# A change to a kernel

A Trainium2 kernel in Tile. Each change is traced through the code before it is run; then its result is given, and at the end why.

## The inputs

From the reference program:

~~~python
D_MODEL = 1024
BATCH = 1
SEQ = 512
DEPTH = 2
DEC_BATCH = 8
DEC_SEQ = 4
PAST_LEN = 4096
PAGE_SIZE = 128
N_BRANCH = 4
MIX_W = D_MODEL // N_BRANCH
POOL_WINDOWS = (2, 4, 8, 16)
POOL_GROUPS = len(POOL_WINDOWS)
POOL_GW = MIX_W // POOL_GROUPS
POOL_PAST = max(POOL_WINDOWS) - 1
RET_HEADS = 4
RET_DK = MIX_W // RET_HEADS
RET_DV = MIX_W // RET_HEADS
RET_CHUNK = 128
ROPE_BASE = 10000.0
SC_WIDTH = 3
RWKV_HEADS = 4
RWKV_HD = MIX_W // RWKV_HEADS
LORA_W = 64
LORA_A = 64
LORA_G = 128
RWKV_COLS = 3 * MIX_W + LORA_W + LORA_A + LORA_G
D_FF = 2816
FFN_WIDTH = 3
NORM_EPS = 1e-6
GN_EPS = 1e-6
RWKV_LN_EPS = 64e-5
L2_EPS = 1e-12
COL_POOL = 0
COL_RET = COL_POOL + MIX_W
COL_SC = COL_RET + 4 * MIX_W
COL_RWKV = COL_SC + 3 * MIX_W
COL_GATE = COL_RWKV + RWKV_COLS
IN_COLS = COL_GATE + N_BRANCH * D_MODEL
kernel_name = 'hybrid_pool_ret_sconv_rwkv7_step'
~~~

The reference program's inputs, by name, type and shape:

~~~text
x_prompt: float32 [1, 512, 1024]
x_sample: float32 [8, 4, 1024]
c_prompt: float32 [1, 1024]
c_sample: float32 [8, 1024]
state_pool: float32 [2, 8, 15, 256]
state_ret: float32 [2, 8, 4, 64, 64]
state_sconv: float32 [2, 8, 2, 256]
state_shift: float32 [2, 8, 1024]
state_wkv: float32 [2, 8, 4, 64, 64]
state_ffn: float32 [2, 8, 2, 5632]
w_ada: float32 [2, 1024, 6144]
b_ada: float32 [2, 6144]
norm1_g: float32 [2, 1024]
norm2_g: float32 [2, 1024]
w_in: float32 [2, 1024, 7168]
pool_w: float32 [2, 4, 64, 64]
pool_scale: float32 [2, 256]
sc_w: float32 [2, 3, 256]
rw_mu: float32 [2, 1024]
rw_w0: float32 [2, 256]
rw_w_lora: float32 [2, 64, 256]
rw_a0: float32 [2, 256]
rw_a_lora: float32 [2, 64, 256]
rw_g_lora: float32 [2, 128, 256]
rw_k_k: float32 [2, 256]
rw_k_a: float32 [2, 256]
rw_r_k: float32 [2, 4, 64]
rw_ln_g: float32 [2, 256]
rw_ln_b: float32 [2, 256]
w_br: float32 [2, 4, 256, 1024]
w_out: float32 [2, 1024, 1024]
w_up: float32 [2, 1024, 5632]
ffn_w: float32 [2, 3, 5632]
w_down: float32 [2, 2816, 1024]
final_g: float32 [1024]
~~~

## The kernel

This version passes the check below. Parts that the changes do not touch are left out, as marked.

~~~python
import math
from contextlib import ExitStack
import numpy as np
import concourse.bass as bass
import concourse.tile as tile
from concourse import mybir
from concourse._compat import with_exitstack
F32 = mybir.dt.float32
F32R = mybir.dt.float32r
AF = mybir.ActivationFunctionType
ALU = mybir.AluOpType
MUL, ADD, SUB, MAX = ALU.mult, ALU.add, ALU.subtract, ALU.max
D = 1024
SEQ = 512
NB = 8
DT = 4
TOK = SEQ + NB * DT
HALF = TOK // 2
PAST_LEN = 4096
D_FF = 2816
NU = 138
D_G, D_S, D_P = 15, 15, 15
KAPPA = -math.exp(-0.5)
RW_UNITS = [22, 23, 18, 19, 16, 17, 20, 21]
SC_UNITS = [10, 14, 12, 11, 15, 13]
PO_UNITS = [0, 1]
RET_UNITS = [2, 4, 6, 8, 3, 5, 7, 9]
FFN_PARTS = [(0, 8), (8, 12), (12, 16), (16, 22)]
C_IDENT, C_ONES, C_BONES, C_TRI, C_TRS, C_MSK, C_MSS, C_RETM, C_RETS, C_MST, C_BM, C_INVC, C_INVW, C_G512, C_G4, C_STK = (
    0, 128, 256, 416, 544, 576, 640, 704, 832, 864, 896, 904, 934, 936, 938, 384)
NCST = 940
P_G1, P_G2, P_BADA, P_PSC, P_SCW, P_MU, P_A0, P_KK, P_KA, P_RK, P_LNG, P_LNB, P_FFW, P_FG = (
    0, 8, 16, 64, 66, 72, 80, 82, 84, 86, 88, 90, 92, 224)
NPAR = 232
@with_exitstack
def tile_hybrid_step(ctx: ExitStack, tc: tile.TileContext, io: dict):
    nc = tc.nc
    V, S, G, PE = nc.vector, nc.scalar, nc.gpsimd, nc.tensor
    L = io["wst"].shape[0]
    cnt = [0]
    def nm(s):
        cnt[0] += 1
        return f"{s}_{cnt[0]}"
    base = ctx.enter_context(tc.tile_pool(name="base", bufs=1))
    parp = ctx.enter_context(tc.tile_pool(name="parp", bufs=2))
    t4p = ctx.enter_context(tc.tile_pool(name="t4p", bufs=14))
    zrp = ctx.enter_context(tc.tile_pool(name="zrp", bufs=10))
    zsp = ctx.enter_context(tc.tile_pool(name="zsp", bufs=5))
    wp = ctx.enter_context(tc.tile_pool(name="wp", bufs=4))
    drp = ctx.enter_context(tc.tile_pool(name="drp", bufs=2, space=bass.MemoryType.DRAM))
    psd = ctx.enter_context(tc.tile_pool(name="psd", bufs=3, space=bass.MemoryType.PSUM))
    psm = ctx.enter_context(tc.tile_pool(name="psm", bufs=5, space=bass.MemoryType.PSUM))
    def T4(dt=F32, w=(4, TOK)):
        return t4p.tile([128, *w], dt, tag="t4", name=nm("t4"))
    def ZR(n=562, dt=F32):
        return zrp.tile([128, n], dt, tag="zr", name=nm("zr"))
    def ZS(n):
        return zsp.tile([128, n], F32, tag="zs", name=nm("zs"))
    def PM():
        return psm.tile([128, 512], F32, tag="m", name=nm("pm"))
    def PD():
        return psd.tile([128, 512], F32, tag="d", name=nm("pd"))
    def smp(ap):
        return ap.rearrange("p (b t) -> p b t", t=DT)
    sc = base.tile([128, 8, 32], F32, name="sc")
    S.dma_start(sc, io["ct"])
    cst = base.tile([128, NCST], F32, name="cst")
    S.dma_start(cst[:, 0:C_TRI], io["cst"][:, 0:C_TRI])
    ident = cst[:, C_IDENT:C_IDENT + 128]
    ones = cst[:, C_ONES:C_ONES + 128]
    bones = cst[:, C_BONES:C_BONES + 128]
    eps = base.tile([128, 4], F32, name="eps")
    V.memset(eps[:, 3:4], 1e-6)
# ... lines 74 to 77 left out
    for l in range(L):
        pars.append(parp.tile([128, NPAR], F32, tag="par", name=nm("par")))
# ... lines 80 to 82 left out
    def extra_t4():
        t = T4(F32R, w=(2176,))
        return t[:, 0:1024], t[:, 1024:2048]
    order = [(l, u) for l in range(L) for u in range(NU)]
    wpos, held, subs, raw_q = [0], set(), {}, []
    def load_raw():
        l, u = order[wpos[0] + len(raw_q)]
        raw = wp.tile([128, 1024], F32, tag="raw", name=nm("raw"), bufs=3)
        nc.sync.dma_start(raw, io["wst"][l, u])
        raw_q.append((l, u, raw))
    def load_next(n=10):
        if not raw_q:
            load_raw()
        l, u, raw = raw_q.pop(0)
        wpos[0] += 1
        dst = extra_pools.get((l, u))
        if dst is None:
            hi = wp.tile([128, 1024], F32R, tag="whi", name=nm("whi"))
            lo = wp.tile([128, 1024], F32R, tag="wlo", name=nm("wlo"))
# ... lines 102 to 105 left out
        def sub():
            if subs.pop((l, u), None):
                (G if (l, u) in ((0, 1), (0, 2)) else V).tensor_tensor(out=lo, in0=raw, in1=hi, op=SUB)
        subs[(l, u)] = sub
        later(n, sub)
        wloaded[(l, u)] = (hi, lo)
    def fill():
        while wpos[0] < len(order):
            x = order[wpos[0]] in extra_pools
            if not x and len(held) == 4:
                break
            load_next()
            if x:
                break
    def done(l, u):
        held.discard((l, u))
        fill()
    def getw(l, u):
        while (l, u) not in wloaded:
            load_next()
        if (l, u) in subs:
            subs[(l, u)]()
        return wloaded[(l, u)]
    def mm3(ps, w, s, x, first, last):
        hi, lo = w
        a, b = hi[:, s * 128:(s + 1) * 128], lo[:, s * 128:(s + 1) * 128]
        xh, xl = x
        PE.matmul(ps, lhsT=a, rhs=xh, start=first, stop=False)
        PE.matmul(ps, lhsT=a, rhs=xl, start=False, stop=False)
        PE.matmul(ps, lhsT=b, rhs=xh, start=False, stop=last)
        nmm[0] += 3
        slot()
    nmm, gens, laters = [0], [], []
    def later(n, fn):
        laters.append((nmm[0] + n, fn))
    def flush(everything=True):
        while True:
            due = next((e for e in laters if everything or e[0] <= nmm[0]), None)
            if due is None:
                return
            laters.remove(due)
            due[1]()
    def spawn(g, after=0, slack=0, first=True):
        e = {"due": nmm[0] + abs(after), "pe": after >= 0, "g": g, "slack": slack, "tile": False, "first": first}
        gens.append(e)
        return e
    def step(e):
        with tc.high_priority() if e["first"] else ExitStack():
            d = next(e["g"], None)
        if d is None:
            gens.remove(e)
            return
        d, e["tile"], e["first"] = (*d, e["first"])[:3] if isinstance(d, tuple) else (d, False, e["first"])
        e["due"], e["pe"] = nmm[0] + abs(d), d >= 0
    def slot():
        flush(False)
        for e in [e for e in gens if not e["pe"] and nmm[0] >= e["due"]]:
            step(e)
        due = [e for e in gens if e["pe"] and nmm[0] >= e["due"]]
        urgent = [e for e in due if not e["slack"]]
        tiled = any(e["tile"] for e in urgent)
        for e in due:
            late = nmm[0] - e["due"]
            if tiled or late >= (1 if urgent else 4) * e["slack"]:
                step(e)
    def finish(e):
        flush()
        while e in gens:
            step(e)
            flush()
    HS = [(0, HALF), (HALF, TOK)]
    def unit(w, s0, xs, half):
        ps = PD()
        c0, c1 = HS[half]
        n = len(xs)
        for k, (xh, xl) in enumerate(xs):
            mm3(ps[:, :HALF], w, s0 + k, (xh[:, c0:c1], xl[:, c0:c1]), k == 0, k == n - 1)
        return ps
    sgc = ZR(256)
    S.activation(sgc, sc.rearrange("p k j -> p (k j)"), AF.Sigmoid)
    V.tensor_tensor(out=sc.rearrange("p k j -> p (k j)"), in0=sc.rearrange("p k j -> p (k j)"), in1=sgc, op=MUL)
    mods = [parp.tile([128, 48, 9], F32, tag="mod", name=nm("mod")) for _ in range(L)]
    scl = [parp.tile([128, 2, 8, 9], F32, tag="scl", name=nm("scl")) for _ in range(L)]
    def scales(l, secs, ks):
        m = mods[l].rearrange("p (s k) j -> p s k j", k=8)
        for i, (q, pg) in enumerate(((1, P_G1), (4, P_G2))):
            if q in secs:
                V.scalar_tensor_tensor(
                    out=scl[l][:, i, ks, :], in0=m[:, q, ks, :], scalar=1.0,
                    in1=pars[l][:, pg:pg + 8][:, ks].unsqueeze(2).broadcast_to([128, ks.stop - ks.start, 9]), op0=ADD, op1=MUL)
    def ada_first(k):
        ps = PM()
# ... lines 198 to 208 left out
        V.tensor_tensor(
            out=mods[0].rearrange("p (s k) j -> p s k j", k=8)[:, 0:2, k, :],
            in0=ps[:, 256:274].rearrange("p (s j) -> p s j", s=2),
            in1=pars[0][:, P_BADA:P_BADA + 16].rearrange("p (s k) -> p s k", k=8)[:, :, k:k + 1].broadcast_to([128, 2, 9]),
# ... lines 213 to 215 left out
    def ada(l, secs, ns, pair, load, gap):
        W = 256 * ns
        steps = [(q, k) for q in secs[::ns] for k in range(8)]
        nxt = [load(*x) for x in steps[:pair]]
        yield gap
        close = None
        for i in range(0, len(steps), pair):
            cur = nxt
            sec, k0 = steps[i]
            if k0 == 0:
                ps = PM()
            for k, raw in enumerate(cur, k0):
                for n in range(4):
                    PE.matmul(ps[32 * n:32 * n + 32, 0:W], lhsT=sc[:, k, :], rhs=raw[:, W * n:W * n + W],
                              start=(k == 0), stop=(k == 7))
            if close:
                close()
                close = None
            nxt = [load(*x) for x in steps[i + pair:i + 2 * pair]]
            if k0 + pair == 8:
                sb = ZR(W)
                S.copy(sb, ps[:, 0:W])
                def close(sec=sec, sb=sb):
                    pt = PM()
                    for q in range(2 * ns):
                        PE.transpose(pt[:, q * 128:(q + 1) * 128], sb[:, q * 128:(q + 1) * 128], ident)
                    V.tensor_tensor(
                        out=mods[l][:, 8 * sec:8 * sec + 8 * ns, :].rearrange("p (n q) j -> p n q j", q=2 * ns),
                        in0=pt[:, 0:W].rearrange("p (q n j) -> p n q j", q=2 * ns, n=4)[:, :, :, 0:9],
                        in1=pars[l][:, P_BADA + 8 * sec:P_BADA + 8 * sec + 8 * ns].rearrange("p (n q) -> p n q", q=2 * ns).unsqueeze(3)
                        .broadcast_to([128, 4, 2 * ns, 9]), op=ADD)
                    scales(l, range(sec, sec + ns), slice(0, 8))
            yield gap
        close()
    def ada_load(l, ns, wide):
        def f(sec, k):
            if wide:
                t = T4(w=(2176,))[:, 0:1024 * ns]
            else:
                t = wp.tile([128, 1024], F32, tag="raw", name=nm("raw"), bufs=3)
            nc.sync.dma_start(t.rearrange("p (s n) -> p s n", s=ns), io["wada"][l, sec:sec + ns, k].rearrange("s p n -> p s n"))
            return t
        return f
    def xk(xt, k):
        return xt[k // 4][:, k % 4, :]
    def sum_sq(acc, x, eng=V):
        sq = ZR(x.shape[1])
        S.activation(sq, x, AF.Square)
        if acc is None:
            return sq
        later(5, lambda: eng.tensor_tensor(out=acc, in0=acc, in1=sq, op=ADD))
        return acc
    def rstd_sqrt(acc):
        flush()
        ps = PM()
        PE.matmul(ps[:, 0:HALF], lhsT=ones, rhs=acc, start=True, stop=True)
        rs = ZR(HALF)
        S.activation(rs, ps[:, 0:HALF], AF.Sqrt, bias=EPS6)
        return rs
    def mod_prompt(u, k, half, sA, shA):
        npc = HALF if half == 0 else SEQ - HALF
        S.activation(u[:, :npc], u[:, :npc], AF.Identity, bias=shA[:, k, 0:1], scale=sA[:, k, 0:1])
    def mod_samples(u, k, half, sA, shA):
        if half == 1:
            us = smp(u[:, SEQ - HALF:HALF])
            V.tensor_tensor(out=us, in0=us, in1=sA[:, k, 1:9].unsqueeze(2).broadcast_to([128, NB, DT]), op=MUL)
            V.tensor_tensor(out=us, in0=us, in1=shA[:, k, 1:9].unsqueeze(2).broadcast_to([128, NB, DT]), op=ADD)
    def hilo_of(k, half, hh):
        c0, c1 = HS[half]
        return hh[k // 4][:, k % 4, c0:c1], hh[2 + k // 4][:, k % 4, c0:c1]
    def norm_half(xt, half, acc, sA, shA, hh):
        c0, c1 = HS[half]
        rs = rstd_sqrt(acc)
        yield -8
        V.reciprocal(rs, rs)
        yield -10
        us = {}
        for i in range(11):
            if i < 8:
                us[i] = ZR(HALF)
                V.tensor_tensor(out=us[i], in0=xk(xt, i)[:, c0:c1], in1=rs, op=MUL)
            if 0 <= i - 1 < 8:
                mod_samples(us[i - 1], i - 1, half, sA, shA)
                mod_prompt(us[i - 1], i - 1, half, sA, shA)
            if 0 <= i - 2 < 8:
                S.copy(hilo_of(i - 2, half, hh)[0], us[i - 2])
            if 0 <= i - 3:
                hi, lo = hilo_of(i - 3, half, hh)
                (V if half else G).tensor_tensor(out=lo, in0=us[i - 3], in1=hi, op=SUB)
            yield -9 if half == 0 else -6
    def norm_final(xt, half, acc):
        c0, c1 = HS[half]
        rs = rstd_sqrt(acc)
        V.reciprocal(rs, rs)
        yield -6
        for k in range(8):
            x = xk(xt, k)[:, c0:c1]
            if k % 4 == 3:
                S.activation(x, x, AF.Copy, scale=pars[0][:, P_FG + k:P_FG + k + 1])
                G.tensor_tensor(out=x, in0=x, in1=rs, op=MUL)
            else:
                V.scalar_tensor_tensor(out=x, in0=x, scalar=pars[0][:, P_FG + k:P_FG + k + 1], in1=rs, op0=MUL, op1=MUL)
            (nc.sync if k % 2 else S).dma_start(io["o_y"][:, k:k + 1, c0:c1], xt[k // 4][:, k % 4:k % 4 + 1, c0:c1])
            yield -6
    def both_halves(run, norm):
        ng = None
        for half in range(2):
            acc = None
            for m in range(8):
                acc = sum_sq(acc, run(m, half), G if half and m < 6 else V)
                fill()
            if ng:
                finish(ng)
            ng = spawn(norm(half, acc), 24, first=False)
        return ng
    def new_hh():
        return [T4(F32R) for _ in range(4)]
    def ops_of(hh):
        return [(hh[k // 4][:, k % 4, :], hh[2 + k // 4][:, k % 4, :]) for k in range(8)]
    def residual(xt, m, ps, half, gate):
        c0, c1 = HS[half]
        npc = HALF if half == 0 else SEQ - HALF
        x = xk(xt, m)
        with tc.high_priority():
            V.scalar_tensor_tensor(out=x[:, c0:c0 + npc], in0=ps[:, :npc], scalar=gate[:, m, 0:1], in1=x[:, c0:c0 + npc],
                                   op0=MUL, op1=ADD)
            if half == 1:
                t = ZS(32)
                V.tensor_tensor(out=smp(t), in0=smp(ps[:, npc:HALF]),
                                in1=gate[:, m, 1:9].unsqueeze(2).broadcast_to([128, NB, DT]), op=MUL)
        if half == 1:
            V.tensor_tensor(out=x[:, SEQ:TOK], in0=x[:, SEQ:TOK], in1=t, op=ADD)
        return x[:, c0:c1]
    def par_rows(par):
        return slice(64 * par, 64 * par + 64)
    def kv_rows(par):
        return slice(64, 128) if par == 0 else slice(0, 64)
    def b_rows(q, p):
        return slice(64 * (1 - q) + 32 * p, 64 * (1 - q) + 32 * p + 32)
    def k_rows(q, p):
        return b_rows(q, 1 - p)
    def a_cols(q):
        return slice(32 * q, 32 * q + 32)
    def r_cols(q):
        return a_cols(1 - q)
    def g_rows(q, p):
        return slice(64 * p + 32 * q, 64 * p + 32 * q + 32)
    def ln_bones(src_halves, n, scale, bias, out, floor=None):
        for c0, c1 in HS:
            ps = PM()
            PE.matmul(ps[:, :HALF], lhsT=bones, rhs=src_halves[:, c0:c1], start=True, stop=True)
            if floor is not None:
                V.tensor_scalar(out=out[:, c0:c1], in0=ps[:, :HALF], scalar1=floor, scalar2=None, op0=MAX)
                S.activation(out[:, c0:c1], out[:, c0:c1], AF.Ln, bias=ZERO)
            else:
                S.activation(out[:, c0:c1], ps[:, :HALF], AF.Ln, bias=bias, scale=scale)
    def exp_half(out):
        S.activation(out[:, 0:TOK], out[:, 0:TOK], AF.Exp, scale=-0.5)
    def split_hilo(src, hi, lo, n=6):
        S.copy(hi, src)
        later(n, lambda: V.tensor_tensor(out=lo, in0=src, in1=hi, op=SUB))
    def rwkv(l, za, zb, M, yD):
        par = pars[l]
# ... lines 379 to 387 left out
        for p in range(2):
            sq = ZR(TOK)
            S.activation(sq, za[:, 2 + p, :], AF.Square, scale=par[:, P_KK + p:P_KK + p + 1])
            sqs.append(sq)
        yield 36
        for T0 in (0, 2, 4):
# ... lines 394 to 408 left out
        for p in range(2):
            rs = ZR(TOK)
            ln_bones(sqs[p], TOK, None, None, rs, floor=1e-24)
            rss.append(rs)
        for rs in rss:
            exp_half(rs)
# ... lines 415 to 426 left out
        LG = [T4(w=(17, 2, 64)) for _ in range(2)]
        BK = T4(w=(17, 2, 64))
# ... lines 429 to 442 left out
        def products(T, e1):
# ... lines 444 to 447 left out
            E = e1[:, 0:2 * n].rearrange("p (q x) -> p q x", q=2)
# ... lines 449 to 478 left out
        for T in range(5):
# ... lines 480 to 508 left out
            if T == 3:
                scr1 = drp.tile([64, 32, 32], F32, tag="scr1", name=nm("scr1"))
# ... lines 511 to 519 left out
        for p in range(2):
            rk = ZR(TOK)
            V.tensor_tensor(out=rk, in0=zb[:, p, :], in1=za[:, 2 + p, :], op=MUL)
            rks.append(rk)
        yield 20
        psA2 = PM()
# ... lines 526 to 539 left out
        scr2 = drp.tile([64, 16, 2, 32], F32, tag="scr2", name=nm("scr2"))
        zaf = za.rearrange("p a b -> p (a b)")
        Nb = zaf[:, 0:1024].rearrange("p (s t) -> p s t", t=32)
        X = zaf[:, 1024:1536].rearrange("p (s t) -> p s t", t=32)
# ... lines 544 to 547 left out
        XT = T4(w=(17, 128))
# ... lines 549 to 562 left out
        def substitute(s):
            nq, m = s // 2 + 1, 31 - s
            V.tensor_tensor(out=tm[:, 0:nq, 0:m], in0=X[:, 0:nq, s:s + 1].broadcast_to([128, nq, m]),
                            in1=Nb[:, s:s + 1, s + 1:32].broadcast_to([128, nq, m]), op=MUL)
            V.tensor_tensor(out=X[:, 0:nq, s + 1:32], in0=X[:, 0:nq, s + 1:32], in1=tm[:, 0:nq, 0:m], op=ADD)
# ... lines 568 to 579 left out
        def values(t0):
            psV = PM()
            for p in range(2):
                PE.transpose(psV[:, 128 * p:128 * p + 128], zb[:, 2 + p, t0:t0 + 128], ident)
            vT = M["pool"].tile([128, 2, 2, 64], F32, tag="vt", name=nm("vt"), bufs=2)
            S.copy(vT.rearrange("r p q i -> r (p q i)"), psV[:, 0:256])
            return vT
        def newZ(blocks):
            Z = [M["pool"].tile([128, 2, 2, 64], F32, tag=f"z{q}", name=nm("z"), bufs=2) for q in range(2)]
            for q in range(2):
                for p in range(2):
                    G.memset(Z[q][b_rows(q, p), :, p, :], 0.0)
                    for c, (vT, j) in enumerate(blocks):
                        V.tensor_copy(Z[q][k_rows(q, p), c, p, :], vT[32 * j:32 * j + 32, p, q, :])
            return Z
        def g_out(psG):
            gs = M["pool"].tile([128, 64], F32, tag="gs", name=nm("gs"), bufs=2)
            for q in range(2):
                for p in range(2):
                    r = g_rows(q, p)
                    (V.tensor_copy if q else S.copy)(gs[r], psG[r, 128 * q + 64 * p:128 * q + 64 * p + 64])
            return gs
        def sa_of(ch, gs, Zc):
            psS = PM()
            PE.matmul(psS[:, 0:64], lhsT=XT[:, ch, :], rhs=gs, start=True, stop=True)
            for q in range(2):
                for p in range(2):
                    r = b_rows(q, p)
                    (V.tensor_copy if q else S.copy)(Zc[q][r, p, :], psS[r, 0:64])
        def cols(x):
            return x.rearrange("r p t -> r (p t)")
# ... lines 611 to 620 left out
        Z = newZ([(vT, 0), (vT, 1)])
# ... lines 622 to 627 left out
        for ch in range(16):
# ... lines 629 to 660 left out
            if ch < 15:
                Zt, cn = (Z, 1) if c % 2 == 0 else (Zn, 0)
                E = M["pool"].tile([128, 2, 64], F32, tag="pt", name=nm("pt"), bufs=2)
# ... lines 664 to 672 left out
            else:
                Pn = M["pool"].tile([128, 2, 64], F32, tag="pn", name=nm("pn"), bufs=1)
# ... lines 675 to 677 left out
            if c % 2:
                Z = Zn
# ... lines 680 to 758 left out
    def retention(l, p, rt, M, yB):
# ... lines 760 to 778 left out
        for ps in pss:
            sm = ZR(512)
            V.tensor_tensor(out=sm.rearrange("j (T i) -> j T i", T=4), in0=ps.rearrange("j (T i) -> j T i", T=4),
                            in1=cst[:, C_RETM:C_RETM + 128].unsqueeze(1).broadcast_to([128, 4, 128]), op=MUL)
            sms.append(sm)
        yield 46, True
        ps = PM()
# ... lines 786 to 844 left out
        S.activation(S0, S0, AF.Copy, scale=cst[:, C_G4 + p:C_G4 + p + 1])
# ... lines 846 to 853 left out
        if p == 0:
            yB.append(T4(F32R))
        split_hilo(o, yB[0][:, 2 * p, :], yB[0][:, 2 * p + 1, :])
    def retentions(l, rts, M, yB):
        while not (M.get("ret0") and M.get("scan_done")):
            yield -6
        yield 18, True
        yield from retention(l, 0, rts[0], M, yB)
        while not M.get("ret1"):
            yield -6
        yield 18, True
        yield from retention(l, 1, rts[1], M, yB)
    def pad_evac(fn, dst, ps, half, pad):
        with tc.high_priority():
            if half == 0:
                fn(dst[:, pad:pad + HALF], ps[:, :HALF], slice(0, HALF))
            else:
                n = SEQ - HALF
                fn(dst[:, pad + HALF:pad + SEQ], ps[:, :n], slice(HALF, SEQ))
                d = dst[:, pad + SEQ:pad + SEQ + NB * (pad + DT)].rearrange("p (b t) -> p b t", b=NB)
                fn(d[:, :, pad:pad + DT], smp(ps[:, n:HALF]), None)
    def first_units(k):
        if k == 0:
            flush()
        xh, xl = hh[k // 4][:, k % 4, :], hh[2 + k // 4][:, k % 4, :]
        for half in range(2):
            c0, c1 = HS[half]
            for i in range(3):
                mm3(ps0[half][i][:, :HALF], wloaded[(0, i)], k, (xh[:, c0:c1], xl[:, c0:c1]), k == 0, k == 7)
    xs_dram = drp.tile([128, 8, TOK], F32, tag="xs", name="xs")
    xt = [T4(), T4()]
    for i in range(4):
        nc.sync.dma_start(xt[i // 2][:, 2 * (i % 2):2 * (i % 2) + 2], io["xT"][:, 2 * i:2 * i + 2])
    raws = []
    def raw_first(k):
        raws.append(T4(w=(2176,)))
        nc.sync.dma_start(raws[k][:, 0:2048], io["wada0"][k])
    for k in range(3):
# ... lines 892 to 895 left out
    for k in range(3, 4):
        raw_first(k)
    acc = None
    for k in range(8):
        acc = sum_sq(acc, xk(xt, k))
    flush()
    afs = [ada_first(k) for k in range(8)]
    rss = [rstd_sqrt(acc[:, c0:c1]) for c0, c1 in HS]
    for rs in rss:
        V.reciprocal(rs, rs)
    next(afs[0])
    hh = new_hh()
    ps0 = [[PD() for _ in range(3)], [PM() for _ in range(3)]]
    xh0 = [[xk(xt, k)[:, c0:c1] for c0, c1 in HS] for k in range(8)]
    def normed(k):
        for x, rs in zip(xh0[k], rss):
            V.tensor_tensor(out=x, in0=x, in1=rs, op=MUL)
    normed(0)
    for k in range(8):
# ... lines 915 to 921 left out
        for half in (1, 0):
            mod_samples(xh0[k][half], k, half, scl[0][:, 0], mods[0][:, 0:8, :])
            mod_prompt(xh0[k][half], k, half, scl[0][:, 0], mods[0][:, 0:8, :])
        if k < 7:
            normed(k + 1)
        for half in range(2):
# ... lines 928 to 939 left out
    for l in range(L):
        par = pars[l]
        mod = mods[l]
        mctx = ExitStack()
        mp = mctx.enter_context(tc.tile_pool(name=f"mix{l}", bufs=1, reuse_waits="tile"))
        M = {"pool": mp}
        ld = nc.sync if l == 0 else G
        M["lora"] = mp.tile([128, 768], F32, name=nm("lora"))
        ld.dma_start(M["lora"], io["lora"][l])
        pw = mp.tile([128, 2, 128], F32, name=nm("pw"))
        ld.dma_start(pw, io["poolw"][l])
        sinv = mp.tile([128, 3, 32], F32, name=nm("sinv"))
        M["sinv"] = [sinv[:, i] for i in range(3)]
        M["dec"] = mp.tile([128, 2, 24], F32, name=nm("dec"))
        M["oma"] = mp.tile([128, 2], F32, name=nm("oma"))
        M["rkb"] = mp.tile([128, 2, 128], F32, name=nm("rkb"))
        M["nkk"] = mp.tile([128, 2], F32, name=nm("nkk"))
        G.tensor_scalar(out=M["nkk"], in0=par[:, P_KK:P_KK + 2], scalar1=-1.0, scalar2=None, op0=MUL)
        omm = mp.tile([128, 8], F32, name=nm("omm"))
        spo = mp.tile([128, 2, NB, 15], F32, name=nm("spo"))
        ld.dma_start(spo, io["s_pool"][l])
        ssc = mp.tile([128, 2, NB, 2], F32, name=nm("ssc"))
        ld.dma_start(ssc, io["s_sc"][l])
        ssh = mp.tile([128, 8, NB], F32, name=nm("ssh"))
        ld.dma_start(ssh, io["s_shift"][l])
        osh = mp.tile([128, 8, 9], F32, name=nm("osh"))
        osc = mp.tile([128, 2, 9, 2], F32, name=nm("osc"))
        opo = mp.tile([128, 2, 9, 15], F32, name=nm("opo"))
# ... lines 968 to 975 left out
        def evac_rw(i, ps, half):
# ... lines 977 to 985 left out
            if half == 1:
                G.tensor_copy(osh[:, i, :], zt[:, SEQ:SEQ + 33:4])
                G.tensor_copy(zt[:, SEQ:SEQ + 32:4], ssh[:, i, :])
                later(0 if i == 7 else 6, lambda: V.scalar_tensor_tensor(
                    out=zt_[:, sl, :], in0=zt[:, 0:TOK], scalar=par[:, P_MU + i:P_MU + i + 1], in1=zt_[:, sl, :],
                    op0=MUL, op1=ADD))
# ... lines 992 to 1001 left out
        else:
            for i in (4, 5):
                extra_pools[(l, i)] = extra_t4
            for half in range(2):
                for i in range(6):
                    evac_rw(i, unit(getw(l, i), 0, hops, half), half)
                    if half:
                        done(l, i)
                    else:
                        fill()
                finish(ng)
            nfirst = 6
        for i in range(nfirst, 8):
            w = getw(l, i)
            for half in range(2):
                evac_rw(i, unit(w, 0, hops, half), half)
# ... lines 1018 to 1025 left out
        scs = {}
        def conv3(u, wcol, n=5):
            cv = ZR(560)
            S.activation(cv, u[:, 0:560], AF.Copy, scale=wcol(0))
            def rest():
                V.scalar_tensor_tensor(out=cv, in0=u[:, 1:561], scalar=wcol(1), in1=cv, op0=MUL, op1=ADD)
                V.scalar_tensor_tensor(out=cv, in0=u[:, 2:562], scalar=wcol(2), in1=cv, op0=MUL, op1=ADD)
            later(n, rest)
            return cv
        for j, uid in enumerate(SC_UNITS):
            w = getw(l, ui)
            p = uid % 2
            kind = ("C", "B", "h")[(uid - 10) // 2]
            for half in range(2):
# ... lines 1040 to 1046 left out
                elif kind == "h":
# ... lines 1048 to 1051 left out
                    C = scs["C"]
                    def fn(o, i, sl):
                        cin = C[:, sl] if sl is not None else smp(C[:, SEQ:TOK])
                        V.tensor_tensor(out=o, in0=i, in1=cin, op=MUL)
                    pad_evac(fn, scs["u"], ps, half, 2)
                    if half == 1:
                        u = scs["u"]
                        G.tensor_copy(osc[:, p], u[:, 512:562].rearrange("p (x t) -> p x t", t=2)[:, 0:25:3, :])
                        scs["cv"] = conv3(u, lambda t: par[:, P_SCW + 2 * t + p:P_SCW + 2 * t + p + 1])
                else:
                    cv = scs["cv"]
# ... lines 1063 to 1065 left out
                    if half == 1:
# ... lines 1067 to 1073 left out
                        def lows(p=p, cv=cv, ys=ys):
                            V.tensor_tensor(out=yC[:, 2 * p + 1, 0:SEQ], in0=cv[:, 0:SEQ], in1=yC[:, 2 * p, 0:SEQ], op=SUB)
                            V.tensor_tensor(out=yC[:, 2 * p + 1, SEQ:TOK], in0=ys, in1=yC[:, 2 * p, SEQ:TOK], op=SUB)
                        later(8, lows)
                        if p == 1:
                            G.dma_start(io["o_sc"][l], osc)
            done(l, ui)
            ui += 1
        acc = []
        mix = None
        def gates(ys, first, last, hooks=()):
# ... lines 1085 to 1087 left out
            def project(m, wb, wu, gss):
                y = ys()
                yops = [(y[:, 0, :], y[:, 1, :]), (y[:, 2, :], y[:, 3, :])]
                if first and m % 4 == 0:
                    acc.append(T4())
                a = acc[m // 4][:, m % 4, :]
                for half in range(2):
                    c0, c1 = HS[half]
# ... lines 1096 to 1101 left out
                    if last:
                        later(4, lambda a=a[:, c0:c1], hl=hilo_of(m, half, mix): split_hilo(a, *hl))
                if m % 4 == 3:
                    done(l, wu)
            todo = []
            lag = max(1, len(hooks))
            for m in range(8):
                if m % 4 == 0:
                    wb, wu = getw(l, ui), ui
                    ui += 1
                w = getw(l, ui)
                ui += 1
                gss = []
                for half in range(2):
                    ps = unit(w, 0, hops, half)
                    gs = ZR(HALF)
                    with tc.high_priority():
                        S.activation(gs, ps[:, :HALF], AF.Sigmoid)
                    gss.append(gs)
                done(l, ui - 1)
                if m < len(hooks):
                    hooks[m]()
                if m >= lag:
                    while todo:
                        project(*todo.pop(0))
                todo.append((m, wb, wu, gss))
            project(*todo.pop())
        gates(lambda: yC, True, False)
        yA = T4(F32R)
        mms = []
        for p, uid in enumerate(PO_UNITS):
            w = getw(l, ui)
            ui += 1
            pu = T4(w=(2176,))
# ... lines 1136 to 1138 left out
            for half in range(2):
                ps = unit(w, 0, hops, half)
                pad_evac(lambda o, i, sl: S.copy(o, i), u, ps, half, 15)
            done(l, ui - 1)
            G.tensor_copy(opo[:, p], u[:, 508:679].rearrange("p (b t) -> p b t", t=19)[:, :, 4:19])
            lo, al = slice(64, 128), slice(0, 128)
            adds = [(al, b2, u, 1), (lo if p == 0 else al, b4, b2, 2)] + ([(al, b2, b4, 4), (lo, b4, b2, 8)] if p else [])
            need = 0
            for i, (rows, o, x, sh) in enumerate(adds):
                need += sh
                later(6 + 8 * i, lambda rows=rows, o=o, x=x, sh=sh, f=need: V.tensor_tensor(
                    out=o[rows, f:679], in0=x[rows, f:679], in1=x[rows, f - sh:679 - sh], op=ADD))
            mm = ZR(TOK)
            def means(q, p=p, u=u, f=(b2, b4), mm=mm):
                r, f = par_rows(q), f[q]
                fs = f[r, 527:679].rearrange("p (b t) -> p b t", b=NB)[:, :, 15:19]
                us = u[r, 527:679].rearrange("p (b t) -> p b t", b=NB)[:, :, 15:19]
                iw = cst[r, C_INVW + p:C_INVW + p + 1]
                V.scalar_tensor_tensor(out=mm[r, 0:SEQ], in0=f[r, 15:527], scalar=iw, in1=u[r, 15:527], op0=MUL, op1=SUB)
                V.scalar_tensor_tensor(out=smp(mm[r, SEQ:TOK]), in0=fs, scalar=iw, in1=us, op0=MUL, op1=SUB)
                V.tensor_tensor(out=mm[r, 0:15], in0=f[r, 15:30], in1=cst[r, C_INVC + 15 * p:C_INVC + 15 * p + 15], op=MUL)
                V.tensor_tensor(out=mm[r, 0:15], in0=mm[r, 0:15], in1=u[r, 15:30], op=SUB)
            for q in range(2):
                later(6 + 8 * len(adds) + 8 * q, lambda q=q, f=means: f(q))
            mms.append(mm)
        G.dma_start(io["o_pool"][l], opo)
        def pool_linear(p):
            flush()
            ya = ZR(TOK)
            for half in range(2):
                c0, c1 = HS[half]
                ps = PM()
                PE.matmul(ps[:, :HALF], lhsT=pw[:, p, :], rhs=mms[p][:, c0:c1], start=True, stop=True)
                S.activation(ya[:, c0:c1], ps[:, :HALF], AF.Copy, scale=par[:, P_PSC + p:P_PSC + p + 1])
            split_hilo(ya, yA[:, 2 * p, :], yA[:, 2 * p + 1, :])
        gates(lambda: yA, False, False, [lambda: pool_linear(0), lambda: pool_linear(1)])
        rts = {}
        rets = spawn(retentions(l, rts, M, yB), -6)
        for j, uid in enumerate(RET_UNITS):
            p, kind = j // 4, j % 4
            w = getw(l, ui)
            ui += 1
            if kind == 0:
# ... lines 1182 to 1200 left out
            if kind < 2:
                for blk in range(4):
                    G.dma_start(qs[32 * blk:32 * blk + 32, :], qn[32 * (blk ^ 1):32 * (blk ^ 1) + 32, :])
                later(36, lambda qn=qn, t=tb[0]: V.tensor_tensor(out=qn, in0=qn, in1=t, op=MUL))
                later(36, lambda qs=qs, t=tb[1]: G.tensor_tensor(out=qs, in0=qs, in1=t, op=MUL))
                later(52, lambda o=rt[:, kind, :], qn=qn, qs=qs: V.tensor_tensor(out=o, in0=qn, in1=qs, op=ADD))
            done(l, ui - 1)
            if kind == 3:
                flush()
                M[f"ret{p}"] = True
        gates(lambda: yD[0], False, False, [lambda: None, lambda: finish(rw)])
        gates(lambda: yB[0], False, True, [lambda: None, lambda: finish(rets)])
        if l == 0:
            finish(ada0)
        mctx.close()
        wctx = ExitStack()
        wop = wctx.enter_context(tc.tile_pool(name=f"wo{l}", bufs=1, reuse_waits="tile"))
        def extra():
            return (wop.tile([128, 1024], F32R, name=nm("woh")), wop.tile([128, 1024], F32R, name=nm("wol")))
        for i in range(4):
            extra_pools[(l, ui + 4 + i)] = extra if i < 2 else extra_t4
        xt = [T4(), T4()]
        for i in range(2):
            nc.sync.dma_start(xt[i], xsrc[:, 4 * i:4 * i + 4])
        mops = ops_of(mix)
        hh = new_hh()
        o0, ui = ui, ui + 8
        def run_out(m, half):
            x = residual(xt, m, unit(getw(l, o0 + m), 0, mops, half), half, mod[:, 16:24, :])
            if half == 1:
                done(l, o0 + m)
            return x
        ng = both_halves(run_out, lambda half, acc: norm_half(xt, half, acc, scl[l][:, 1], mod[:, 24:32, :], hh))
        wctx.close()
        fctx = ExitStack()
        fp = fctx.enter_context(tc.tile_pool(name=f"ffn{l}", bufs=1, reuse_waits="tile"))
        sff = fp.tile([128, 44, NB, 2], F32, name=nm("sff"))
        G.dma_start(sff, io["s_ffn"][l])
        off = fp.tile([128, 44, 9, 2], F32, name=nm("off"))
        hops = ops_of(hh)
        if l + 1 < L:
            ada5 = spawn(ada(l, [5], 1, 2, ada_load(l, 1, True), 48), -60)
        upads = {}
        acts = {}
        def evac_up(j, s, ps, half):
            if half == 0:
                u = ZR(562)
                upads[(j, s)] = u
                G.memset(u[:, 0:2], 0.0)
                G.tensor_copy(u[:, 514:562].rearrange("p (b t) -> p b t", b=NB)[:, :, 0:2], sff[:, 22 * s + j])
            u = upads[(j, s)]
            pad_evac(lambda o, i, sl: S.copy(o, i), u, ps, half, 2)
            if half == 1:
                G.tensor_copy(off[:, 22 * s + j], u[:, 512:562].rearrange("p (x t) -> p x t", t=2)[:, 0:25:3, :])
        def finish_up(j):
            cvs = []
            for s in range(2):
                wc = P_FFW + 3 * (22 * s + j)
                cvs.append(conv3(upads.pop((j, s)), lambda t, wc=wc: par[:, wc + t:wc + t + 1], 16 + 14 * s))
            if j % 2 == 0:
                acts[j // 2] = T4(F32R)
            a = acts[j // 2]
            later(34, lambda: S.activation(cvs[0], cvs[0], AF.Silu))
            def product():
                pr = ZR(TOK)
                V.tensor_tensor(out=pr[:, 0:SEQ], in0=cvs[0][:, 0:SEQ], in1=cvs[1][:, 0:SEQ], op=MUL)
                sv = [cv[:, 512:560].rearrange("p (b t) -> p b t", t=6)[:, :, 2:6] for cv in cvs]
                V.tensor_tensor(out=smp(pr[:, SEQ:TOK]), in0=sv[0], in1=sv[1], op=MUL)
                later(8, lambda: split_hilo(pr, a[:, 2 * (j % 2), :], a[:, 2 * (j % 2) + 1, :]))
            later(46, product)
        def up_pairs(js, first=False):
            nonlocal ui
            if first:
                for half in range(2):
                    for i, j in enumerate(js):
                        for s in range(2):
                            evac_up(j, s, unit(getw(l, ui + 2 * i + s), 0, hops, half), half)
                            if half:
                                done(l, ui + 2 * i + s)
                            else:
                                fill()
                        if half:
                            finish_up(j)
                    finish(ng)
                ui += 2 * len(js)
                return
            for j in js:
                for s in range(2):
                    w = getw(l, ui)
                    ui += 1
                    for half in range(2):
                        evac_up(j, s, unit(w, 0, hops, half), half)
                    done(l, ui - 1)
                finish_up(j)
        def down(part):
            nonlocal ui
            k0, k1 = FFN_PARTS[part]
            K = k1 - k0
            aops = [(acts[k // 2][:, 2 * (k % 2), :], acts[k // 2][:, 2 * (k % 2) + 1, :]) for k in range(k0, k1)]
            base_u = ui
            ui += K
            def run(m, half):
                ps = PD()
                c0, c1 = HS[half]
                for k in range(K):
                    ti = m * K + k
                    w = getw(l, base_u + ti // 8)
                    xh, xl = aops[k]
                    mm3(ps[:, :HALF], w, ti % 8, (xh[:, c0:c1], xl[:, c0:c1]), k == 0, k == K - 1)
                x = residual(xt, m, ps, half, mod[:, 40:48, :])
                if half == 1:
                    for i in range(m * K // 8, (m + 1) * K // 8):
                        done(l, base_u + i)
                return x
            if part == 3:
                return run
            for m in range(8):
                for half in range(2):
                    run(m, half)
        for i in (4, 5):
            extra_pools[(l, ui + i)] = extra_t4
        up_pairs([0, 1, 2], True)
        up_pairs(range(3, 10))
        if l + 1 < L:
            finish(ada5)
            ada_next = spawn(ada(l + 1, range(6), 2, 2, ada_load(l + 1, 2, True), 60), -12)
        down(0)
        up_pairs(range(10, 14))
        down(1)
        up_pairs(range(14, 22))
        G.dma_start(io["o_ffn"][l], off)
        down(2)
        if l + 1 < L:
            finish(ada_next)
        for i in range(4, FFN_PARTS[3][1] - FFN_PARTS[3][0]):
            extra_pools[(l, ui + i)] = extra_t4
        if l + 1 < L:
            nxt = new_hh()
            ng = both_halves(
                down(3), lambda half, acc: norm_half(xt, half, acc, scl[l + 1][:, 0], mods[l + 1][:, 0:8, :], nxt))
            for i in range(2):
                nc.sync.dma_start(xs_dram[:, 4 * i:4 * i + 4], xt[i])
            xsrc = xs_dram
            hh = nxt
        else:
            finish(both_halves(down(3), lambda half, acc: norm_final(xt, half, acc)))
        fctx.close()
def _constants():
    c = np.zeros((128, NCST), np.float32)
    i = np.arange(128)
    r = np.arange(128) % 32
    c[:, C_IDENT:C_IDENT + 128] = np.eye(128)
    c[:, C_ONES:C_ONES + 128] = 1.0 / 1024
    c[:, C_BONES:C_BONES + 128] = (i[:, None] // 64 == i[None, :] // 64)
    same = (i[:, None] // 32 == i[None, :] // 32)
    c[:, C_TRI:C_TRI + 128] = KAPPA * (same & (i[:, None] <= i[None, :]))
    j = np.arange(32)
    same4 = (j[:, None] // 4 == j[None, :] // 4)
    c[:32, C_TRS:C_TRS + 32] = KAPPA * (same4 & (j[:, None] <= j[None, :]))
    c[:, C_MSK:C_MSK + 32] = r[:, None] < j[None, :]
    c[:, C_MSK + 32:C_MSK + 64] = r[:, None] <= j[None, :]
    s4 = (r[:, None] // 4 == j[None, :] // 4)
    c[:, C_MSS:C_MSS + 32] = s4 & (r[:, None] < j[None, :])
    c[:, C_MSS + 32:C_MSS + 64] = s4 & (r[:, None] <= j[None, :])
    for o in (C_MSK, C_MSS):
        c[0:64, o:o + 64] = np.roll(c[0:64, o:o + 64], 32, axis=1)
    c[:, C_RETM:C_RETM + 128] = i[:, None] <= i[None, :]
    c[:, C_RETS:C_RETS + 32] = s4 & (r[:, None] <= j[None, :])
    c[:, C_MST:C_MST + 32] = s4 & (r[:, None] > j[None, :])
    c[:, C_BM:C_BM + 8] = (r[:, None] // 4 == np.arange(8)[None, :])
    w = np.array([[2, 8], [4, 16]])[i // 64]
    for p in range(2):
        c[:, C_INVC + 15 * p:C_INVC + 15 * p + 15] = 1.0 / np.minimum(w[:, p:p + 1], np.arange(15)[None, :] + 1)
    c[:, C_INVW:C_INVW + 2] = 1.0 / w
    h = np.arange(4, dtype=np.float64)
    lg = np.log1p(-(2.0 ** (-5.0 - h)))
    for p in range(2):
        hp = 2 * p + i // 64
        c[:, C_G512 + p] = np.exp(lg[hp] * SEQ)
        c[:, C_G4 + p] = np.exp(lg[hp] * DT)
    c[:, C_STK:C_STK + 32] = r[:, None] == np.arange(32)[None, :]
    xinit = np.zeros((128, 16, 32), np.float32)
    for par in range(2):
        for q in range(16):
            xinit[64 * par:64 * par + 64, q, 2 * q + par] = 1.0
    half = 32
    inv = np.float32(10000.0) ** (-np.arange(half, dtype=np.float32) / np.float32(half))
    pos = np.concatenate([np.arange(SEQ), np.tile(PAST_LEN + np.arange(DT), NB)]).astype(np.float32)
    idx = np.concatenate([np.arange(SEQ), np.tile(np.arange(DT), NB)]).astype(np.float64)
    ang = (pos[None, :] * inv.astype(np.float32)[:, None]).astype(np.float32).astype(np.float64)
    cosv, sinv = np.cos(ang), np.sin(ang)
    d = i % 64
    cos = cosv[d % 32]
    sin = np.where(d[:, None] < 32, -1.0, 1.0) * sinv[d % 32]
    rope = np.zeros((4, 128, 2, TOK), np.float32)
    for p in range(2):
        g = lg[2 * p + i // 64][:, None]
        dq = np.exp(g * (idx + 1.0)[None, :])
        dk = np.exp(-g * (idx + 1.0)[None, :]) * 64.0 ** -0.5
        for kind, dd in ((0, dq), (1, dk)):
            rope[2 * kind + p, :, 0] = cos * dd
            rope[2 * kind + p, :, 1] = sin * dd
    return c, xinit, rope
def _tiles(w):
    k, m = w.shape
    return w.reshape(k // 128, 128, m // 128, 128).transpose(2, 0, 1, 3)
def _units(t):
    t = t.reshape(-1, 8, 128, 128)
    return t.transpose(0, 2, 1, 3).reshape(-1, 128, 1024)
def _stream(w_in, w_br, w_out, w_up, w_down):
    ti = _tiles(w_in)
    tb = [_tiles(w_br[n]) for n in range(4)]
    out = [_units(ti[RW_UNITS + SC_UNITS])]
    def branch(n):
        for h in range(0, 8, 4):
            out.append(_units(np.ascontiguousarray(tb[n][h:h + 4])))
            out.append(_units(ti[24 + 8 * n + h:28 + 8 * n + h]))
    branch(2)
    out.append(_units(ti[PO_UNITS]))
    branch(0)
    out.append(_units(ti[RET_UNITS]))
    branch(3)
    branch(1)
    out.append(_units(_tiles(w_out)))
    tu = _tiles(w_up)
    td = _tiles(w_down)
    def up(a, b):
        out.append(_units(tu[[x for j in range(a, b) for x in (j, 22 + j)]]))
    def down(part):
        a, b = FFN_PARTS[part]
        out.append(_units(np.ascontiguousarray(td[:, a:b])))
    up(0, 10)
    down(0)
    up(10, 14)
    down(1)
    up(14, 22)
    down(2)
    down(3)
    return np.concatenate(out, 0)
def _cols(v, n):
    return v.reshape(n, 128).T
def _pack(a):
    L = a["w_in"].shape[0]
    f = np.float32
    x = np.concatenate([a["x_prompt"].reshape(SEQ, D), a["x_sample"].reshape(NB * DT, D)], 0)
    io = {"xT": np.ascontiguousarray(x.T.reshape(8, 128, TOK).transpose(1, 0, 2))}
    ct = np.zeros((128, 8, 32), f)
    ct[:, :, 0] = _cols(a["c_prompt"][0], 8)
    for b in range(NB):
        ct[:, :, 1 + b] = _cols(a["c_sample"][b], 8)
    io["ct"] = ct
    io["wst"] = np.stack([_stream(a["w_in"][l], a["w_br"][l], a["w_out"][l], a["w_up"][l], a["w_down"][l]) for l in range(L)])
    io["wada"] = np.ascontiguousarray(a["w_ada"].reshape(L, 8, 128, 6, 1024).transpose(0, 3, 1, 2, 4))
    io["wada0"] = np.ascontiguousarray(
        a["w_ada"][0].reshape(8, 128, 6, 8, 128)[:, :, 0:2].transpose(3, 1, 2, 0, 4)).reshape(8, 128, 2048)
    par = np.zeros((L, 128, NPAR), f)
    lora = np.zeros((L, 128, 768), f)
    poolw = np.zeros((L, 128, 2, 128), f)
    rwt = [u - 16 for u in RW_UNITS]
    for l in range(L):
        par[l, :, P_G1:P_G1 + 8] = _cols(a["norm1_g"][l], 8)
        par[l, :, P_G2:P_G2 + 8] = _cols(a["norm2_g"][l], 8)
        par[l, :, P_BADA:P_BADA + 48] = _cols(a["b_ada"][l], 48)
        par[l, :, P_PSC:P_PSC + 2] = _cols(a["pool_scale"][l], 2)
        for t in range(3):
            par[l, :, P_SCW + 2 * t:P_SCW + 2 * t + 2] = _cols(a["sc_w"][l, t], 2)
            par[l, :, P_FFW + t:P_FFW + 132:3] = _cols(a["ffn_w"][l, t], 44)
        par[l, :, P_MU:P_MU + 8] = _cols(a["rw_mu"][l], 8)[:, rwt]
        for off, key in ((P_A0, "rw_a0"), (P_KK, "rw_k_k"), (P_KA, "rw_k_a"), (P_LNG, "rw_ln_g"), (P_LNB, "rw_ln_b")):
            par[l, :, off:off + 2] = _cols(a[key][l], 2)
        par[l, :, P_RK:P_RK + 2] = _cols(a["rw_r_k"][l].reshape(256), 2)
        par[l, :, P_FG:P_FG + 8] = _cols(a["final_g"], 8)
        lora[l, 0:64, 0:256] = a["rw_w_lora"][l]
        lora[l, 64, 0:256] = a["rw_w0"][l]
        lora[l, 64:128, 256:512] = a["rw_a_lora"][l]
        lora[l, :, 512:768] = a["rw_g_lora"][l]
        for g in range(4):
            q = 64 * (g % 2)
            poolw[l, q:q + 64, g // 2, q:q + 64] = a["pool_w"][l, g]
    io["par"], io["lora"], io["poolw"] = par, lora, poolw
    io["s_pool"] = np.ascontiguousarray(a["state_pool"].reshape(L, NB, 15, 2, 128).transpose(0, 4, 3, 1, 2))
    io["s_sc"] = np.ascontiguousarray(a["state_sconv"].reshape(L, NB, 2, 2, 128).transpose(0, 4, 3, 1, 2))
    io["s_shift"] = np.ascontiguousarray(a["state_shift"].reshape(L, NB, 8, 128).transpose(0, 3, 2, 1)[:, :, rwt])
# ... lines 1484 to 1490 left out
def _outs(L):
    return {"o_y": (128, 8, TOK), "o_pool": (L, 128, 2, 9, 15), "o_ret_p": (L, 128, 2, 64), "o_ret_s": (L, 128, 2, 512),
            "o_sc": (L, 128, 2, 9, 2), "o_shift": (L, 128, 8, 9), "o_wkv_p": (L, 128, 2, 64), "o_wkv_s": (L, 128, 2, 512),
            "o_ffn": (L, 128, 44, 9, 2)}
# ... lines 1495 to 1509 left out
def kernel(**inputs):
# ... lines 1511 to 1513 left out
    L = a["w_in"].shape[0]
# ... lines 1515 to 1517 left out
    for name, v in arrays.items():
        feed[f"in_{name}"] = np.ascontiguousarray(v)
        io[name] = nc.dram_tensor(f"in_{name}", v.shape, mybir.dt.from_np(v.dtype), kind="ExternalInput").ap()
    outs = _outs(L)
    for name, shape in outs.items():
        io[name] = nc.dram_tensor(name, shape, F32, kind="ExternalOutput").ap()
# ... lines 1524 to 1529 left out
~~~

## The check

Each version is built for the chip and then run in the instruction-level simulator with its race detector on. The run must end, and the outputs must be finite and agree with the reference within bounds. A version can fail by a data race, a semaphore race, a deadlock, NaN or inf, wrong values, a read of memory that it has not written, or a refusal by the build. The simulator fills memory that was never written with NaN and refuses most reads of bytes that still belong to an earlier tile. Tile gives a tile its slot at its first write; tiles of one tag take their slots in the order in which the code first writes them, while other ready work may be reordered; a deadlock over slots is found when the kernel is built.

## Change 1, to the kernel above

~~~diff
--- before.py
+++ after.py
@@ -25,7 +25,7 @@
 SC_UNITS = [10, 14, 12, 11, 15, 13]
 PO_UNITS = [0, 1]
 RET_UNITS = [2, 4, 6, 8, 3, 5, 7, 9]
-FFN_PARTS = [(0, 8), (8, 12), (12, 16), (16, 22)]
+FFN_PARTS = [(0, 8), (8, 14), (14, 22)]
 C_IDENT, C_ONES, C_BONES, C_TRI, C_TRS, C_MSK, C_MSS, C_RETM, C_RETS, C_MST, C_BM, C_INVC, C_INVW, C_G512, C_G4, C_STK = (
     0, 128, 256, 416, 544, 576, 640, 704, 832, 864, 896, 904, 934, 936, 938, 384)
 NCST = 940
@@ -1256,18 +1256,18 @@
             cvs = []
             for s in range(2):
                 wc = P_FFW + 3 * (22 * s + j)
-                cvs.append(conv3(upads.pop((j, s)), lambda t, wc=wc: par[:, wc + t:wc + t + 1], 16 + 14 * s))
+                cvs.append(conv3(upads.pop((j, s)), lambda t, wc=wc: par[:, wc + t:wc + t + 1], (8 + 6 * s) if j >= 20 else (16 + 14 * s)))
             if j % 2 == 0:
                 acts[j // 2] = T4(F32R)
             a = acts[j // 2]
-            later(34, lambda: S.activation(cvs[0], cvs[0], AF.Silu))
+            later(18 if j >= 20 else 34, lambda: S.activation(cvs[0], cvs[0], AF.Silu))
             def product():
                 pr = ZR(TOK)
                 V.tensor_tensor(out=pr[:, 0:SEQ], in0=cvs[0][:, 0:SEQ], in1=cvs[1][:, 0:SEQ], op=MUL)
                 sv = [cv[:, 512:560].rearrange("p (b t) -> p b t", t=6)[:, :, 2:6] for cv in cvs]
                 V.tensor_tensor(out=smp(pr[:, SEQ:TOK]), in0=sv[0], in1=sv[1], op=MUL)
                 later(8, lambda: split_hilo(pr, a[:, 2 * (j % 2), :], a[:, 2 * (j % 2) + 1, :]))
-            later(46, product)
+            later(27 if j >= 20 else 46, product)
         def up_pairs(js, first=False):
             nonlocal ui
             if first:
@@ -1299,20 +1299,31 @@
             aops = [(acts[k // 2][:, 2 * (k % 2), :], acts[k // 2][:, 2 * (k % 2) + 1, :]) for k in range(k0, k1)]
             base_u = ui
             ui += K
+            opened = []
             def run(m, half):
-                ps = PD()
                 c0, c1 = HS[half]
-                for k in range(K):
-                    ti = m * K + k
-                    w = getw(l, base_u + ti // 8)
-                    xh, xl = aops[k]
-                    mm3(ps[:, :HALF], w, ti % 8, (xh[:, c0:c1], xl[:, c0:c1]), k == 0, k == K - 1)
+                def rows(m, ps, ks):
+                    for k in ks:
+                        ti = m * K + k
+                        w = getw(l, base_u + ti // 8)
+                        xh, xl = aops[k]
+                        mm3(ps[:, :HALF], w, ti % 8, (xh[:, c0:c1], xl[:, c0:c1]), k == 0, k == K - 1)
+                if part == 2 and half == 0 and m < 3:
+                    if m == 0:
+                        opened.extend(PD() for _ in range(3))
+                        for i in range(3):
+                            rows(i, opened[i], range(6))
+                    ps = opened[m]
+                    rows(m, ps, range(6, 8))
+                else:
+                    ps = PD()
+                    rows(m, ps, range(K))
                 x = residual(xt, m, ps, half, mod[:, 40:48, :])
                 if half == 1:
                     for i in range(m * K // 8, (m + 1) * K // 8):
                         done(l, base_u + i)
                 return x
-            if part == 3:
+            if part == 2:
                 return run
             for m in range(8):
                 for half in range(2):
@@ -1325,25 +1336,24 @@
             finish(ada5)
             ada_next = spawn(ada(l + 1, range(6), 2, 2, ada_load(l + 1, 2, True), 60), -12)
         down(0)
-        up_pairs(range(10, 14))
+        up_pairs(range(10, 16))
         down(1)
-        up_pairs(range(14, 22))
+        up_pairs(range(16, 22))
         G.dma_start(io["o_ffn"][l], off)
-        down(2)
         if l + 1 < L:
             finish(ada_next)
-        for i in range(4, FFN_PARTS[3][1] - FFN_PARTS[3][0]):
+        for i in range(4, FFN_PARTS[2][1] - FFN_PARTS[2][0]):
             extra_pools[(l, ui + i)] = extra_t4
         if l + 1 < L:
             nxt = new_hh()
             ng = both_halves(
-                down(3), lambda half, acc: norm_half(xt, half, acc, scl[l + 1][:, 0], mods[l + 1][:, 0:8, :], nxt))
+                down(2), lambda half, acc: norm_half(xt, half, acc, scl[l + 1][:, 0], mods[l + 1][:, 0:8, :], nxt))
             for i in range(2):
                 nc.sync.dma_start(xs_dram[:, 4 * i:4 * i + 4], xt[i])
             xsrc = xs_dram
             hh = nxt
         else:
-            finish(both_halves(down(3), lambda half, acc: norm_final(xt, half, acc)))
+            finish(both_halves(down(2), lambda half, acc: norm_final(xt, half, acc)))
         fctx.close()
 def _constants():
     c = np.zeros((128, NCST), np.float32)
@@ -1431,11 +1441,10 @@
         out.append(_units(np.ascontiguousarray(td[:, a:b])))
     up(0, 10)
     down(0)
-    up(10, 14)
+    up(10, 16)
     down(1)
-    up(14, 22)
+    up(16, 22)
     down(2)
-    down(3)
     return np.concatenate(out, 0)
 def _cols(v, n):
     return v.reshape(n, 128).T
~~~

### Trace

**Step 1. Hunks.**
- `FFN_PARTS`: four parts (8, 4, 4, 6) become three (8, 6, 8).
- `finish_up`: for j >= 20 the delays become 8/14, 18 and 27. This touches tag "zr" and the moment `acts[10]` is written.
- `down`: `run` gains `rows` and `opened`. In part 2, half 0, m < 3, three "d" banks are open at once. The returned runner is part 2.
- Main flow: up 10..16, down(1), up 16..22, then `down(2)` as the runner. `extra_pools` gets i = 4..7 (tag "t4") instead of 4, 5.
- `_stream`: the same order on the host.

**Step 2. Does the weight stream still match `NU = 138`?** RW 8 + SC 6 + four branches of 10 + PO 2 + RET 8 + out 8 + up 44 = 116. Down was 8+4+4+6 = 22 and is now 8+6+8 = 22, so the total is still 138. The stream order up(0,10), down 0, up(10,16), down 1, up(16,22), down 2 equals the kernel's order. No `FFN_PARTS[3]` or `down(3)` is left in the changed code.

**Step 3. Part 1 with K = 6.** `td[:, 8:14]` gives 48 tiles in (m, k) order, so 6 units. For m = 0, ti = 0..5, unit 0, and `range(0, 0)` retires nothing. For m = 1, ti = 6..11 spans units 0 and 1, and `range(0, 1)` retires unit 0, whose last tile is 7. For m = 3, ti = 18..23 lies in unit 2, and `range(2, 3)` retires it. For m = 7, ti = 42..47 is unit 5, and `range(5, 6)` retires it. No unit is retired before its last read, and at most two are needed at once. The activations are k = 8..13; j = 13 is followed by the units of 14 and 15 (192 matmuls), past its last delay of about 60.

**Step 4. Part 2 with K = 8.** ti = 8m + k, so unit base+m and tile k. `range(8*m//8, 8*(m+1)//8)` is [m], retired only in half 1, so all eight units must be resident through half 0. Can they be? `fill` stops at `len(held) == 4`; after the last up unit's `done`, wpos is ui+4 with base..base+3 held. The line adding to `held` lies in the left-out part of `load_next`. At that moment ui+4 is not yet in `extra_pools`, so `fill` breaks there. Then i = 4..7 are registered with the same ui that `down(2)` takes as `base_u`. The three opened groups use units 0, 1, 2, all held. `both_halves` calls `fill()` after each run, and each call loads one extra: unit 4 after m = 0, 5 after m = 1, 6 after m = 2, 7 after m = 3. Each comes before its read at m = 4..7. Residency closes.

**Step 5. Are the 14 "t4" slots enough, or is there a slot deadlock?** In layer 0, at the end of the up phase, live tiles are xt 2, hh 4 and acts 7..10, which is 4. The ada tiles are consumed because `finish(ada_next)` runs before the extras are registered. hh is last read by the up matmuls already emitted, so its 4 slots release without depending on later code. Extras 4..7 add 4: xt 2 + acts 4 + extras 4 = 10. `nxt = new_hh()` is first written by `norm_half` of half 0, stepped during half 1, and adds 4: 14 of 14. Is anything else of that tag first written before acts or extras release? The stream then continues with (1,0)..(1,3), which use whi/wlo as units base..base+3 retire. Unit (1,4) meets `len(held) == 4` and stays unloaded until the next layer's code, where it becomes an `extra_t4` after all down matmuls have been emitted. So it fits exactly, and nothing in the printed lines asks for a fifteenth.

**Step 6. Earlier "t4" peaks.** During up 16..22 the acts are 7..10, four, where the old split kept 6..10, five. During up 10..16 they are 4..7, four: with hh 4 and xt 2 that is 10, plus ada's two preloaded tiles. Ada's next loads follow in code the matmuls that free the current pair. `down(0)` still sees five acts, as its inputs j < 10 are unchanged. The peak before the tail does not grow.

**Step 7. Is `acts[10]` written, in code order, before it is read?** This matters in layer 1, where no `finish(ada_next)` flushes. j = 20 is followed by 96 matmuls of j = 21's units: long enough. For j = 21, with count n0 at `finish_up(21)`: the conv tails run at 9 and 15, Silu at 18, `product` at 27, the `later(8)` split at 36, and the low part, `later(n=6)`, at 42. `slot()` runs `flush(False)` after every third matmul. `rows(i, opened[i], range(6))` for three i is 18 `mm3` = 54 matmuls using k = 0..5, that is j = 14..19. The first read of k = 6 or 7 is `rows(m, ps, range(6, 8))` after 54. Since 42 < 54, both hi and lo are issued earlier, and Tile sees the read-after-write. In layer 0 the full `flush()` runs them in list order (tails, Silu, product, split), also correct.

**Step 8. Inner order of the shorter delays.** The first conv tail at 9 precedes Silu at 18; the second at 15 precedes the product at 27. `cvs`, `a` and `j` are locals of each `finish_up` call, so the closures do not mix.

**Step 9. PSUM banks.** `psd` has 3 bufs and three `PD()` tiles are open. Do they deadlock? The previous tiles of tag "d" belong to j = 21's units, whose `pad_evac` is already emitted. The generators use `PM`, never `PD`. Group 0 ends with k = 7, `residual` reads it, then groups 1 and 2 follow. m = 3 takes a fourth tile whose slot waits on the residual of m = 0, emitted earlier. Each group has its own bank; the Trainium skill's PSUM page says the `first_mm` clear covers the one 2 KiB bank written, so interleaved starts do not clear one another. `start` is set only for k == 0's first matmul and `stop` only at k == 7, once per group.

**Step 10. Names and late binding in `run`.** `rows` takes m as its own parameter and reads c0, c1 of the current call. The first call passes i, so ti = 8i + k, half 0. On m = 1 and 2, `opened[m]` is continued with the same half. In half 1 the `else` path makes a fresh bank and sums all eight k. No product is skipped or doubled.

**Step 11. "zr" slots.** At the tail j = 21 holds two padded inputs, two conv tiles and one product, and `sum_sq` begins only after `run(0, 0)`, when 60 matmuls have passed and those are consumed. Shorter delays release j = 20's tiles earlier. Ten slots hold this.

**Step 12. Weighing.** The numerics change only in how partial sums group before the residual add. The riskiest new accesses are the read of `acts[10]` after 54 matmuls, closed by the chain 27, 36, 42, and the "t4" count of exactly 14, closed by `len(held) == 4` blocking unit (1,4). No fault was found; the forecast is that the check will be passed, with the remaining doubt in the full slot count.

Verdict before the run: it passes the check (chance of passing: 86 in 100).

### Result

The version passed the check.

## Why change 1 passed

A near version read memory that it had not written, or went out of bounds:

~~~text
RuntimeError: Attempt to read data for sbuf tensor t4_2739_21774 (id: 1799) accessed memory that's potentially conflicting with
  - t4_2401_18658 (line 54, id: 1557)
~~~

From that version to this one:

~~~diff
--- before.py
+++ after.py
@@ -1257,9 +1257,9 @@
             for s in range(2):
                 wc = P_FFW + 3 * (22 * s + j)
-                cvs.append(conv3(upads.pop((j, s)), lambda t, wc=wc: par[:, wc + t:wc + t + 1], 16 + 14 * s))
+                cvs.append(conv3(upads.pop((j, s)), lambda t, wc=wc: par[:, wc + t:wc + t + 1], (8 + 6 * s) if j >= 20 else (16 + 14 * s)))
             if j % 2 == 0:
                 acts[j // 2] = T4(F32R)
             a = acts[j // 2]
-            later(34, lambda: S.activation(cvs[0], cvs[0], AF.Silu))
+            later(18 if j >= 20 else 34, lambda: S.activation(cvs[0], cvs[0], AF.Silu))
             def product():
                 pr = ZR(TOK)
@@ -1268,5 +1268,5 @@
                 V.tensor_tensor(out=smp(pr[:, SEQ:TOK]), in0=sv[0], in1=sv[1], op=MUL)
                 later(8, lambda: split_hilo(pr, a[:, 2 * (j % 2), :], a[:, 2 * (j % 2) + 1, :]))
-            later(46, product)
+            later(27 if j >= 20 else 46, product)
         def up_pairs(js, first=False):
             nonlocal ui
@@ -1300,12 +1300,23 @@
             base_u = ui
             ui += K
+            opened = []
             def run(m, half):
-                ps = PD()
                 c0, c1 = HS[half]
-                for k in range(K):
-                    ti = m * K + k
-                    w = getw(l, base_u + ti // 8)
-                    xh, xl = aops[k]
-                    mm3(ps[:, :HALF], w, ti % 8, (xh[:, c0:c1], xl[:, c0:c1]), k == 0, k == K - 1)
+                def rows(m, ps, ks):
+                    for k in ks:
+                        ti = m * K + k
+                        w = getw(l, base_u + ti // 8)
+                        xh, xl = aops[k]
+                        mm3(ps[:, :HALF], w, ti % 8, (xh[:, c0:c1], xl[:, c0:c1]), k == 0, k == K - 1)
+                if part == 2 and half == 0 and m < 3:
+                    if m == 0:
+                        opened.extend(PD() for _ in range(3))
+                        for i in range(3):
+                            rows(i, opened[i], range(6))
+                    ps = opened[m]
+                    rows(m, ps, range(6, 8))
+                else:
+                    ps = PD()
+                    rows(m, ps, range(K))
                 x = residual(xt, m, ps, half, mod[:, 40:48, :])
                 if half == 1:
~~~

The place most likely to break is the first reads of the activation for j = 21, k = 7 of the last down part. It is `acts[10][:, 2]` and `[:, 3]`, which only `later` closures write. Those are emitted by matmul count, and code order fixes what a read sees.

In the near version `run(0, 0)` does k = 0..7 straight through, so k = 7 is read after 21 matmuls, while `later(46, product)` fires at 48, hi at 57 and lo at 63. `acts[10]` already has its slot from j = 20's write, so the read meets an older tile's bytes, as the message says of one t4 tile over another. The message does not name the instruction; layer 1 is likely, because in layer 0 `finish(ada_next)` calls `flush()` first.

Now `rows(i, opened[i], range(6))` for three i puts 54 matmuls ahead, so k = 7 is first read at 57. The shorter delays give 27 for the product, 36 for hi and 42 for lo. Both halves of the edit count: with the old delays lo would come at 63, after 57; without the opened groups, 42 comes after 21 (neither run).

The rule is the code's own emission order together with the check's refusal of bytes of an earlier tile.

On a chip. No chip run of this version is shown, and a pass in the simulator leaves that open.

The trace in hindsight. The forecast was right. Step 7 decided it: it recounted 9, 15, 18, 27, 36 and 42 against 54 matmuls and named layer 1 as the exposed one; k = 7 itself is read only at 57, so its margin is larger still. Step 9 closes the three open banks by the one-bank clear, and the pass agrees. The tag "t4" total of exactly 14 in step 5, the main open doubt, is settled for the build. Steps 4 and 5 rested on the left-out lines of `load_next` that add to `held`, as step 4 said.

To carry over. When a change moves the consumer of a tile closer to closures deferred by matmul count, count the matmuls from the last producer's call to the first read of its final slice, through every nested delay, in the layer that has no flush between.
